# A change to a kernel

A Trainium2 kernel in raw Bass. Each change is traced through the code before it is run; then its result is given, and at the end why.

## The inputs

From the reference program:

~~~python
D_MODEL = 2048
BATCH = 1
SEQ = 256
DEPTH = 1
CHUNK = 64
MIX_WIDTH = D_MODEL
POOL_WIDTH = MIX_WIDTH // 2
POOL_WINDOWS = (2, 4, 8, 16)
POOL_GROUP = POOL_WIDTH // len(POOL_WINDOWS)
HGRN_WIDTH = MIX_WIDTH - POOL_WIDTH
HGRN_HEAD_DIM = 128
HGRN_HEADS = HGRN_WIDTH // HGRN_HEAD_DIM
IN_WIDTH = POOL_WIDTH + 4 * HGRN_WIDTH
D_FF = 4 * D_MODEL
EPS = 1e-6
GRID_W = 64
CTX_LEN = 256
N_MIXERS = 3
N_MOD = 6
NEG_INF = -1e30
D_FF_2 = 5632
FFN_CONV = 3
CHUNK_2 = 128
A_WIDTH = 2 * D_MODEL
A_GROUPS = 16
NA_HEADS = 16
NA_HEAD_DIM = D_MODEL // NA_HEADS
NA_KH_MAX = 8
NA_KW = 16
RNN_WIDTH = D_MODEL
RNN_HEADS = 16
RNN_HEAD_DIM = RNN_WIDTH // RNN_HEADS
RNN_CONV = 4
RG_C = 8.0
N_A_LAYERS = (DEPTH + N_MIXERS - 1) // N_MIXERS
N_B_LAYERS = (DEPTH + N_MIXERS - 2) // N_MIXERS
N_C_LAYERS = (DEPTH + N_MIXERS - 3) // N_MIXERS
_drawn_inputs = setup_inputs
def setup_inputs(seed=0):
    out = dict(first_inputs(seed))
    for name, value in second_inputs(seed + 1).items():
        if name != "x":
            out[name + "_2"] = value
    return out
def setup_inputs(seed=0):
    import zlib
    import numpy as np
    out = dict(_drawn_inputs(seed))
    spreads = {}
    factors = {'pool_b': 4.947,
     'ada_b_2': 2.673,
     'ffn_conv_b_2': 7.666,
     'a_g_v_2': 3.61,
     'a_b_s_2': 2.764}
    for name, (base, spread) in spreads.items():
        noise = np.random.default_rng([zlib.crc32(name.encode()), seed]).standard_normal(out[name].shape)
        drawn = base * np.exp(spread * noise) if base else spread * noise
        out[name] = jnp.asarray(drawn.astype(out[name].dtype))
    for name, factor in factors.items():
        out[name] = (out[name] * factor).astype(out[name].dtype)
    return out
~~~

## The kernel

This version passes the check below. Parts that the changes do not touch are left out, as marked.

~~~python
import concourse.bass as bass
from concourse import mybir
from contextlib import ExitStack
F32 = mybir.dt.float32
F32R = mybir.dt.float32r
I32 = mybir.dt.int32
ACT = mybir.ActivationFunctionType
ALU = mybir.AluOpType
AX = mybir.AxisListType
P = 128
T = 256
D = 2048
KT = D // P
NC = 512
MT = NC // P
UK = 2
UW = UK * NC
RING = 4
# ... lines 19 to 34 left out
G_MLP = 14
G_AV = G_MLP + 32
G_AU = G_AV + 8
G_FF = G_AU + 16
G_FT = G_FF + 24
G_DT = G_FT + 6
GROUPS = G_DT + 4
DTU = 6
UNITS = GU * G_DT + 4 * DTU
VECS = 6
ADA_PER_GROUP = 4
ADA_PER_VEC = 32
H_A, H_F = 16, 24
S_X, S_MIX, S_X1, S_MLP, S_X2, S_ATT, S_END = range(7)
# ... lines 49 to 55 stand in the diff
def units_of(j):
    return DTU if j >= G_DT else GU
def ada_tile(j, i):
    if j in (G_AV - 1, G_AV):
        return None
    if j > G_AV:
        j -= 2
    if not G_MLP <= j < G_MLP + VECS * 8:
# ... lines 64 to 66 left out
def build(nc, xt, wstream, astream, adab, gains, rows, gvrow, cwp, bsp, wsT, poolw, poolp, lbl, masks, corr,
          eye_in, out):
    ctx = ExitStack()
    with ctx:
        ctx.enter_context(nc.sbuf_tensor("slab", [P, SPAN // 4], F32))
# ... lines 72 to 80 left out
        sem = lambda n: ctx.enter_context(nc.semaphore(n))
        KB = 1024
        raw = place("raw", region(16 * KB), [P, RING, UW])
        whi = place("whi", region(16 * KB), [P, RING, UW], F32R)
        wlo = place("wlo", region(16 * KB), [P, RING, UW], F32R)
        xs = place("xs", region(32 * KB), [P, KT, 2 * T], F32R)
# ... lines 87 to 94 left out
        xn = place("xn", o_t, [P, 3, 2, T])
# ... lines 96 to 98 left out
        t1 = place("t1", o_t + 6 * KB, [P, 2, NC])
# ... lines 100 to 141 left out
        mod = place("mod", region(VECS * 64), [P, VECS, KT])
        part = place("part", region(VECS * 128), [P, VECS, 2, KT])
        geff = place("geff", region(64), [P, KT])
        asum = place("asum", region(64), [P, KT])
        eye_back = place("eye_back", region(512), [P, P])
        eye = place("eye", region(512), [P, P])
# ... lines 148 to 155 left out
        msum = place("msum", region(32), [P, 2, 3])
        var = place("var", region(64), [P, 7, 2])
        sd = place("sd", region(64), [P, 7, 2])
        rs = place("rs", region(64), [P, 7, 2])
# ... lines 160 to 167 left out
        bank = [ctx.enter_context(nc.psum_tensor(f"bank{i}", [P, NC], F32)) for i in range(4)]
        mis = [ctx.enter_context(nc.psum_tensor(f"mis{i}", [P, NC], F32)) for i in range(4)]
# ... lines 170 to 184 left out
        lo_ready = sem("lo_ready")
        unit_used = sem("unit_used")
        bank_free = sem("bank_free")
# ... lines 188 to 205 left out
        gx_ready = sem("gx_ready")
        x_new = sem("x_new")
        ss_ready = sem("ss_ready")
        var_ready = sem("var_ready")
# ... lines 210 to 215 stand in the diff
        rsb_made = sem("rsb_made")
        rsb_ready = sem("rsb_ready")
        xs_hi = sem("xs_hi")
        xs_lo = sem("xs_lo")
# ... lines 220 to 225 stand in the diff
        mix_hi = sem("mix_hi")
        mix_lo = sem("mix_lo")
        h_sg = sem("h_sg")
        h_ff = sem("h_ff")
# ... lines 230 to 256 left out
        dve_step = sem("dve_step")
# ... lines 258 to 260 left out
        def same_bank_before(hf, it):
            if it >= 3:
                return item(hf, it - 2)
            return item(0, ITEMS - 3 + it) if hf else None
# ... lines 265 to 271 stand in the diff
            return ap.rearrange("p (a t) -> p a t", a=2)
        def sum_bank(j, b):
            if j < G_FF:
                return bank[2 * (j % 2) + b]
            return (bank, mis)[j % 2][b]
        def evac_at(j):
            if j == G_DT:
                return first_unit(j) + 10
# ... lines 280 to 282 left out
        def _(sp):
            def unit(n):
                if n >= RING:
                    sp.wait_ge(lo_ready, n - RING + 1)
# ... lines 287 to 363 left out
        def _(pe):
            def feature_unit(kt0, n, first, last, pb, second=None, middle=None):
                pe.wait_ge(lo_ready, n + 1)
                slot = n % RING
                for k in range(UK):
                    if middle and k:
                        middle()
                    if second and k:
                        pe.wait_ge(*second)
                    for m in range(MT):
                        o = bank[pb + m // 2][:, (m % 2) * T:(m % 2 + 1) * T]
                        c = slice(k * NC + m * P, k * NC + (m + 1) * P)
                        h, l = xs[:, kt0 + k, 0:T], xs[:, kt0 + k, T:2 * T]
                        st = first and k == 0 and m % 2 == 0
                        sp_ = last and k == UK - 1
                        pe.matmul(o, whi[:, slot, c], h, start=st, stop=False, skip_group_check=True)
# ... lines 380 to 390 stand in the diff
                        pe.matmul(banks[m][:, :], whi[:, slot, c], xs[:, kt0 + k, :], start=first and k == 0, stop=False,
                                  skip_group_check=True)
                    for k in range(UK):
                        c = slice(k * NC + m * P, k * NC + (m + 1) * P)
                        mm = pe.matmul(banks[m][:, 0:T], wlo[:, slot, c], xs[:, kt0 + k, 0:T], start=False,
                                       stop=last and k == UK - 1, skip_group_check=True)
                mm.then_inc(unit_used, 1)
            def token_unit(src, kt0, n, first, last, banks, second=None, middle=None):
                pe.wait_ge(lo_ready, n + 1)
                slot = n % RING
                for k in range(UK):
                    if middle and k:
                        middle()
                    if second and k:
                        pe.wait_ge(*second)
                    c = slice(k * NC, (k + 1) * NC)
                    for b in range(2):
# ... lines 408 to 412 left out
                        mm = pe.matmul(o, h, wlo[:, slot, c], start=False, stop=last and k == UK - 1)
                mm.then_inc(unit_used, 1)
            def token_half(src, kt0, n, last, o, b):
                slot = n % RING
                h = slice(b * P, (b + 1) * P)
                l = slice(T + b * P, T + (b + 1) * P)
                for k in range(UK):
# ... lines 420 to 422 left out
                    mm = pe.matmul(o, src[:, kt0 + k, h], wlo[:, slot, c], start=False, stop=last and k == UK - 1)
                return mm
            def last_unit(src, kt0, n, banks):
                pe.wait_ge(lo_ready, n + 1)
                token_half(src, kt0, n, True, banks[0], 0).then_inc(half_ready, 1)
                token_half(src, kt0, n, True, banks[1], 1).then_inc(unit_used, 1)
            def group(j, src, token=True, wait=None, between=None, by_halves=False, second=None, middle=None):
                n, units = first_unit(j), units_of(j)
                if j >= 2:
                    pe.wait_ge(bank_free, 2 * j if j == G_FF else 2 * j - 2)
                for u in range(units):
                    if wait:
                        pe.wait_ge(*wait(u))
                    if by_halves and u == units - 1:
                        last_unit(src, UK * u, n + u, [sum_bank(j, b)[:, :] for b in range(2)])
# ... lines 438 to 445 stand in the diff
                    if between:
                        between(u)
# ... lines 448 to 462 stand in the diff
                            src = x[:, b, (2 * i + k) * P:(2 * i + k + 1) * P]
# ... lines 464 to 470 stand in the diff
                        return (xs_lo, 8 * z + u + 1) if u else (piece_lo, z + 1)
                    return (xs_lo, 16 + 7 * (z - 2) + u) if u else (tile_lo, 2 * (z - 2) + 1)
# ... lines 473 to 483 stand in the diff
                for m in range(MT):
                    for b in range(2):
                        mm = pe.transpose(mis[pair + m // 2][:, (m % 2) * T + b * P:(m % 2) * T + (b + 1) * P],
                                          t1[:, b, m * P:(m + 1) * P], eye[:, :])
                    if m % 2:
                        mm.then_inc(tr_done, 1)
            def level(hf, it):
                m, b = LEVELS[it - 1], mis[it % 2]
# ... lines 492 to 494 left out
                if m == P:
                    for h in range(4):
                        mm = pe.matmul(b[:, h * P:(h + 1) * P], kk[:, h * T:h * T + P], qe[:, h * T + P:(h + 1) * T],
                                       start=True, stop=True)
                else:
                    pe.wait_ge(h_both, hf * (len(LEVELS) - 1) + it)
                    for h in range(4):
                        k = slice(h * P, (h + 1) * P)
                        mm = pe.matmul(b[:, k].rearrange("p (n m) -> p n m", m=m), kc[:, it % 2, k],
                                       halves(qe[:, h * T:(h + 1) * T], m)[:, :, 1, :], start=True, stop=True)
                mm.then_inc(h_sc, 1)
            def diagonal(hf):
# ... lines 507 to 509 left out
                for s in range(8):
                    h, tt = s // 2, s % 2
                    mm = pe.matmul(mis[2 + tt][:, h * P:(h + 1) * P], kk[:, h * T + tt * P:h * T + (tt + 1) * P],
                                   qq[:, 4 * hf + h, tt * P:(tt + 1) * P], start=True, stop=True)
                mm.then_inc(h_sc, 1)
            def turn():
                pe.wait_ge(h_evac, 2 * ITEMS)
                pe.wait_ge(bank_free, 12)
                for c in range(2):
                    mm = pe.matmul(mis[c][:, :], eye_back[:, :], vv[:, 1, c * NC:(c + 1) * NC], start=True, stop=True)
                mm.then_inc(h_turn, 1)
            def weigh():
                pe.wait_ge(h_turned, 2)
                for hh in range(HEADS):
# ... lines 524 to 528 left out
                    mm = pe.matmul(mis[2 + hf][:, c], sc[:, hf, 1, h, :], v[1], start=False, stop=True)
# ... lines 530 to 540 left out
            def heads_to_features(hf):
                pe.wait_ge(h_y, hf + 1)
                pe.wait_ge(mix_t, 4)
                for hh in range(4 * hf, 4 * hf + 4):
                    for b in range(2):
                        mm = pe.transpose(mis[hh // 2][:, (hh % 2) * T + b * P:(hh % 2) * T + (b + 1) * P],
# ... lines 547 to 549 left out
            def busy(times, operand):
                for _ in range(times):
                    pe.matmul(mis[3][:, 0:P], operand[:, :], operand[:, :], start=True, stop=True)
            def rs_row():
                pe.wait_ge(rsw_ready, 1)
                for b in range(2):
                    mm = pe.matmul(mis[3][:, b * P:(b + 1) * P], rsw[:, b, :], eye[:, :], start=True, stop=True)
# ... lines 557 to 565 left out
            for j in range(G_OUT):
                def between(u, j=j):
                    if (j, u) == (0, 7):
                        rs_row()
                    if (j, u) in work:
                        hf, it = work[(j, u)]
                        level(hf, it) if it else diagonal(hf)
                    if (j, u) == (6, 1):
                        turn()
                    if (j, u) == (6, 3):
                        weigh()
                    if (j, u) == (8, 5):
                        pool()
                    if (j, u) == (9, 6):
                        heads_to_features(0)
                group(j, xs, token=j in (4, 5, 8, 9), wait=normed(0), between=between,
                      second=None if j else (xs_lo, 1), middle=None if j else entering(0))
            for i in range(2 * GU):
                g, u = i // (GU // 2) % 2, i % (GU // 2) + i // GU * (GU // 2)
                if u == 0:
                    pe.wait_ge(bank_free, 2 * (G_OUT + g) - 2)
# ... lines 587 to 590 left out
            for g in (2, 3):
                group(G_OUT + g, hs, by_halves=g == 3)
            pe.wait_ge(mix_lo, 8)
            busy(12, eye)
            enter(1)
            for q in range(4):
# ... lines 597 to 609 stand in the diff
                        if g == 0 and u == 2:
# ... lines 611 to 620 stand in the diff
                    pe.wait_ge(tok_ready, H_A + g)
                for b in range(2):
                    for s in range(2):
                        mm = pe.matmul(mis[b][:, s * T:(s + 1) * T], ws[:, 2 * g + s, :], vs[:, b, s * T:(s + 1) * T],
                                       start=True, stop=True)
                mm.then_inc(mixs_ready, 1)
            for half in range(2):
                for p in range(4):
                    g = 4 * half + p
                    def between(u, p=p, g=g):
                        if u == 2 and p:
                            pe.wait_ge(hid_lo, 2 * (H_A + g - 1))
                            hidden_to_features(H_A + g - 1, 2)
                        if u == 4:
                            if not g:
                                pe.wait_ge(ws_arrived, 16 * 8)
                            spatial(g)
                    group(G_AU + 8 * half + p, xs, wait=normed(2), between=between)
                for g in range(4):
                    def between(u, g=g):
                        if g == 0 and u == 2:
                            pe.wait_ge(hid_lo, 2 * (H_A + 4 * half + 3))
# ... lines 643 to 649 stand in the diff
                for p in range(ups):
                    group(G_FF + 12 * c + p, xs, token=False, wait=normed(3),
                          between=entering(3) if c == 0 and p == 0 else None,
                          second=None if c or p else (tile_lo, 4))
                if c < 2:
                    for g in range(4):
                        group(G_FF + 12 * c + ups + g, hs, wait=lambda u: (hid_lo, 2 * (H_F + 4 * c) + u + 1))
            hid = lambda u: (hid_lo, 2 * (H_F + 8) + u + 1)
            for i in range(2 * DTU):
                g, u = (i // 4 % 2, i % 4) if i < 8 else ((i - 8) // 2, 4 + i % 2)
                j = G_DT + g
                if u == 0:
                    pe.wait_ge(bank_free, 2 * j - 2)
                pe.wait_ge(*hid(u))
                token_unit(hs, UK * u, first_unit(G_DT) + i, u == 0, u == DTU - 1, [sum_bank(j, b) for b in range(2)])
            group(G_DT + 2, hs, wait=hid)
            j = G_DT + 3
            pe.wait_ge(bank_free, 2 * j - 2)
            for u in range(2):
                token_unit(hs, UK * u, first_unit(j) + u, u == 0, False, [sum_bank(j, b) for b in range(2)])
            for u in range(2, DTU):
                pe.wait_ge(lo_ready, first_unit(j) + u + 1)
                mm = token_half(hs, UK * u, first_unit(j) + u, u == DTU - 1, sum_bank(j, 0)[:, :], 0)
# ... lines 673 to 676 left out
        def _(act):
            steps, cells, squares = [0], [0], [0]
            def link(ins):
                ins.then_inc(act_step, 1)
                steps[0] += 1
                act.wait_ge(act_step, steps[0])
# ... lines 683 to 690 left out
            def split(n):
                if n >= UNITS:
                    return
                slot = n % RING
                act.wait_ge(raw_arrived[slot], 16 * (n // RING + 1))
                if n >= RING:
                    act.wait_ge(unit_used, n - RING + 1)
                act.activation(whi[:, slot, :], raw[:, slot, :], ACT.Copy).then_inc(hi_ready, 1)
            def body(j, evac, after=None, done=0, last=True):
                units = units_of(j)
# ... lines 701 to 708 left out
                act.activation(cell(), one[:, :], ACT.Sqrt)
            def sums_read(s):
                act.activation(cell(), one[:, :], ACT.Copy).then_inc(ss_ready, 1)
            def root(s):
                act.wait_ge(var_ready, s + 1)
# ... lines 714 to 720 stand in the diff
                    act.wait_ge(xs_lo, 16 + 7 * (z - 2) + i - 2)
                for k in range(2):
                    t = 2 * i + k
                    ins = act.activation(t1[:, i % 2, k * T:(k + 1) * T], mis[i % 4][:, k * T:(k + 1) * T], ACT.Identity,
                                         scale=geff[:, t:t + 1], bias=mod[:, 2 * (z - 2), t:t + 1])
                ins.then_inc(tm_ready, 1)
            def scaled_features(z, j, after):
                for i in range(8):
                    act.wait_ge(xt_done, 8 * z + i + 1)
                    for k in range(2):
                        t = 2 * i + k
                        ins = act.activation(xs[:, t, 0:T], mis[bank_of(z, i, k)][:, k * T:(k + 1) * T], ACT.Copy,
                                             scale=gain[:, z, t:t + 1])
                        if (i, k) == (0, 0):
                            ins.then_inc(piece_hi, 1)
                    ins.then_inc(xs_hi, 1)
# ... lines 737 to 765 stand in the diff
                    act.activation(hs[:, tile + 2 * m:tile + 2 * m + 2, 0:T], tiles(mis[pair + m][:, :]), ACT.Copy
                                   ).then_inc(hid_hi, 1)
            def prep(hf):
                act.wait_ge(bank_free, 4 * hf + 4)
# ... lines 770 to 799 left out
            def mix_heads(i):
                act.wait_ge(h_tr, i + 1)
                for k in range(2):
                    hh = 2 * i + k
                    ins = act.activation(hs[:, 8 + hh, 0:T], mis[i][:, k * T:(k + 1) * T], ACT.Copy,
                                         scale=pp[:, 2, hh:hh + 1])
# ... lines 806 to 1061 left out
        def _(dve):
            steps = [0]
            def link(ins):
                ins.then_inc(dve_step, 1)
                steps[0] += 1
                dve.wait_ge(dve_step, steps[0])
            def split(n):
                if n >= UNITS:
                    return
                slot = n % RING
                dve.wait_ge(hi_ready, n + 1)
                dve.tensor_tensor(wlo[:, slot, :], raw[:, slot, :], whi[:, slot, :].bitcast(F32), ALU.subtract
                                  ).then_inc(lo_ready, 1)
# ... lines 1075 to 1081 left out
            def body(j, evac, after=None, done=0, keep_back=0, before=None):
                units = units_of(j)
# ... lines 1084 to 1094 left out
            def ada_take(v, behind):
                dve.wait_ge(ada_used, (v + 1) * ADA_PER_VEC)
                dve.wait_ge(lo_ready, behind + 1)
                link(dve.tensor_tensor(asum[:, :], part[:, v, 0, :], part[:, v, 1, :], ALU.add))
                dve.tensor_tensor(mod[:, v, :], asum[:, :], ab[:, v, :], ALU.add).then_inc(mod_ready, 1)
            def variance(s, w, parts=None):
                dve.wait_ge(ss_ready, s + 1)
                dve.tensor_reduce(var[:, s, :], ssq[:, s, :, 0:w] if parts is None else parts, AX.X, ALU.add
                                  ).then_inc(var_ready, 1)
            def inverse(s):
                dve.wait_ge(sd_ready, s + 1)
# ... lines 1106 to 1113 stand in the diff
                ins.then_inc(xn_ready, 1)
            def normed_sum(s, c, w):
                for b in range(2):
                    o = x[:, b, c:c + w]
                    ins = dve.scalar_tensor_tensor(out=o, in0=acc[:, b, c:c + w], scalar=rs[:, s, b:b + 1], in1=o,
                                                   op0=ALU.mult, op1=ALU.add)
# ... lines 1120 to 1128 stand in the diff
                                  xs[:, 2 * i:2 * i + 2, 0:T].bitcast(F32), ALU.subtract).then_inc(xs_lo, 1)
            def scaled_lo(z, i):
                for k in range(2):
                    t = 2 * i + k
                    if (i, k) == (0, 0):
                        dve.wait_ge(piece_hi, z + 1)
                    else:
                        dve.wait_ge(xs_hi, 8 * z + i + 1)
                    ins = dve.scalar_tensor_tensor(out=xs[:, t, T:2 * T], in0=mis[bank_of(z, i, k)][:, k * T:(k + 1) * T],
                                                   scalar=gain[:, z, t:t + 1], in1=xs[:, t, 0:T].bitcast(F32),
                                                   op0=ALU.mult, op1=ALU.subtract)
# ... lines 1140 to 1160 stand in the diff
                    c = slice(tile + 2 * m, tile + 2 * m + 2)
                    dve.tensor_tensor(hs[:, c, T:2 * T], tiles(mis[pair + m][:, :]), hs[:, c, 0:T].bitcast(F32),
                                      ALU.subtract).then_inc(hid_lo, 1)
            def prep(hf):
                dve.wait_ge(h_sg, hf + 1)
# ... lines 1166 to 1219 left out
            def pooled(part):
# ... lines 1221 to 1234 left out
                for g, w in enumerate(WINDOWS):
                    s = (sa, sb_)[g % 2]
                    o = uu[:, 2 * g:2 * g + 2, PAD:]
                    ins = dve.scalar_tensor_tensor(out=o, in0=s[:, 2 * g:2 * g + 2, PAD:], scalar=1.0 / w, in1=o,
# ... lines 1239 to 1263 left out
            def norm_heads(hf):
# ... lines 1265 to 1267 left out
                for b in range(2):
                    o = oo[:, b, hf * NC:(hf + 1) * NC].rearrange("p (h e) -> p h e", e=HD)
                    ins = dve.tensor_tensor(o, o, hv[:, b, h4].rearrange("p (h o) -> p h o", o=1).to_broadcast([P, 4, HD]),
                                            ALU.mult)
                ins.then_inc(h_y, 1)
            def heads_lo(i):
                dve.wait_ge(mix_hi, 5 + i)
                for k in range(2):
                    hh = 2 * i + k
                    ins = dve.scalar_tensor_tensor(out=hs[:, 8 + hh, T:2 * T], in0=mis[i][:, k * T:(k + 1) * T],
# ... lines 1278 to 1280 left out
            def bounds():
# ... lines 1282 to 1285 left out
                dve.tensor_tensor(lb2[:, 1, :], lb2[:, 1, :], lbm[:, :], ALU.subtract).then_inc(lb_s, 1)
                dve.wait_ge(lb_s, 2)
                link(dve.tensor_tensor(lbm[:, :], lb2[:, 0, :], lb2[:, 1, :], ALU.add))
                link(dve.reciprocal(lbm[:, :], lbm[:, :]))
                link(dve.tensor_tensor(lbt[:, :], lb2[:, 0, :], lbm[:, :], ALU.mult))
                link(dve.tensor_scalar(oml[:, :], lbt[:, :], -1.0, 1.0, ALU.mult, ALU.add))
            dve.memset(ones[:, :], 1.0)
            dve.memset(eps[:, :], EPS)
            dve.memset(one[:, :], 1.0).then_inc(cst, 1)
# ... lines 1295 to 1301 stand in the diff
            def scaled_out(j):
                dve.wait_ge(rsb_ready, 1)
                dve.wait_ge(bank_free, 2 * j)
                dve.wait_ge(unit_used, evac_at(j))
                f = rsb[:, :].rearrange("p (o t) -> p o t", o=1).to_broadcast([P, 2, T])
                for b in range(2):
                    dve.tensor_tensor(dsts[j](b), tiles(bank[2 * (j % 2) + b][:, :]), f, ALU.mult).then_inc(bank_free, 1)
# ... lines 1309 to 1356 left out
            def take_mix(g):
                j = G_OUT + g
                for b in range(2):
# ... lines 1360 to 1362 left out
                    dve.tensor_tensor(acc[:, b, g * NC:(g + 1) * NC], bank[2 * (j % 2) + b][:, :],
                                      gmix[:, g * NC:(g + 1) * NC], ALU.mult).then_inc(bank_free, 1)
# ... lines 1365 to 1382 left out
            inverse(S_MIX)
            dve.wait_ge(bank_free, 2 * G_MLP)
            def joined(i):
                if i < 2:
# ... lines 1387 to 1393 stand in the diff
                    o = acc[:, b, g * NC:(g + 1) * NC]
                    if q:
                        ins = dve.tensor_tensor(o, bank[2 * (j % 2) + b][:, :], o, ALU.add)
                    else:
                        ins = dve.tensor_copy(o, bank[2 * (j % 2) + b][:, :])
                    ins.then_inc(bank_free, 1)
            def take_mlp(j, g):
                k = slice(g * NC, (g + 1) * NC)
                if g < 3:
                    dve.wait_ge(unit_used, evac_at(j))
                for b in range(2):
                    if g == 3 and b == 0:
                        dve.wait_ge(half_ready, 2)
                    elif g == 3:
                        dve.wait_ge(unit_used, evac_at(j))
# ... lines 1409 to 1412 left out
                for b in range(2):
                    dve.wait_ge(y_ready, 2 * g + b + 1)
                    dve.tensor_tensor(acc[:, b, k], t1[:, b, :], gmlp[:, k], ALU.mult).then_inc(z_ready, 1)
# ... lines 1416 to 1422 left out
            for q in range(4):
                for p in range(4):
                    j, hg = G_MLP + 8 * q + p, 4 * q + p
# ... lines 1426 to 1433 left out
                for g in range(4):
                    j = G_MLP + 8 * q + 4 + g
                    def after(i, j=j, q=q, g=g):
                        if i == 3 and g == 0:
                            hidden_lo(4 * q + 3, 12, 2)
                        if g == 3 and i == 4:
# ... lines 1440 to 1443 left out
                            if q == 3:
                                dve.scalar_tensor_tensor(out=geff[:, :], in0=mod[:, 1, :], scalar=1.0, in1=gain[:, 2, :],
                                                         op0=ALU.add, op1=ALU.mult)
                    body(j, (lambda: take_mlp(j, g)) if q == 3 else (lambda: add_up(j, q, g)), after=after,
                         keep_back=2 if q == 3 and g == 3 else 0)
            inverse(S_MLP)
# ... lines 1450 to 1471 stand in the diff
            dve.wait_ge(ssv_ready, 1)
            dve.tensor_reduce(rv[:, :], ssv[:, :, :], AX.X, ALU.add).then_inc(var_v, 1)
            dve.wait_ge(sd_v, 1)
            link(dve.reciprocal(rv[:, :], rv[:, :]))
            def scaled_v(g):
# ... lines 1477 to 1479 left out
                for b in range(2):
                    ins = dve.scalar_tensor_tensor(out=vs[:, b, :], in0=vtok[:, b, g * NC:(g + 1) * NC],
                                                   scalar=rv[:, b:b + 1], in1=gvb[:, :], op0=ALU.mult, op1=ALU.mult)
                ins.then_inc(vs_ready, 1)
            def spatial_gate(j, g):
                dve.wait_ge(mixs_ready, g + 1)
                dve.wait_ge(tr_done, 2 * (H_A + g))
                for b in range(2):
                    dve.wait_ge(bank_free, 2 * j + b + 1)
                    for s in range(2):
                        c = slice(s * T, (s + 1) * T)
                        ins = dve.scalar_tensor_tensor(out=t1[:, b, c], in0=mis[b][:, c],
# ... lines 1492 to 1505 left out
            def gated(j, g, gate, squared):
# ... lines 1507 to 1510 left out
                for b in range(2):
                    o = x[:, b, g * NC:(g + 1) * NC]
                    dve.wait_ge(bank_free, 2 * j + b + 1)
                    ins = dve.tensor_tensor(o, o, t0[:, b, :], ALU.add)
# ... lines 1515 to 1533 left out
                        dve.wait_ge(gate_arrived[0], 16)
                    body(j, (lambda: gated_last(j, g, gate2)) if half and g == 3 else (lambda: gated(j, g, gate2, half)),
                         after=after, keep_back=2 if half and g == 3 else 0)
            dve.scalar_tensor_tensor(out=geff[:, :], in0=mod[:, 3, :], scalar=1.0, in1=gain[:, 3, :],
                                     op0=ALU.add, op1=ALU.mult)
# ... lines 1539 to 1545 stand in the diff
                    dve.wait_ge(zl_ready, (2 * pair + (1 if off else 0)) * MT + m + 1)
                    ins = dve.tensor_tensor(z, (bank, mis)[j % 2][m][:, 0:T], z, ALU.add)
                    if m % 2:
                        ins.then_inc(bank_free, 1)
            def taps(b, j, pair, off):
                dve.wait_ge(zt_ready, pair * 4 + (b + 1 + (2 if off else 0)))
                for tap in (0, 2):
                    for m in range(2):
# ... lines 1554 to 1556 left out
                        ins = dve.scalar_tensor_tensor(out=o, in0=zs[:, j % 2, 2 * b + m, s:s + T - 1],
# ... lines 1558 to 1635 left out
    def units(w, cols, rows=None):
# ... lines 1637 to 1712 left out
~~~

## The check

Each version is built for the chip and then run in the instruction-level simulator with its race detector on. The run must end, and the outputs must be finite and agree with the reference within bounds. A version can fail by a data race, a semaphore race, a deadlock, NaN or inf, wrong values, a read of memory that it has not written, or a refusal by the build. The simulator fills memory that was never written with NaN and refuses most reads of bytes that still belong to an earlier tile.

## Change 1, to the kernel above

~~~diff
--- before.py
+++ after.py
@@ -49,7 +49,7 @@
 SQ_MIX, SQ_MLP = 4, 16
 OUT_ACT = 768
 X_PARTS = ((0, T), (T, 2 * T), (2 * T, 4 * T), (4 * T, 6 * T), (6 * T, 8 * T))
-AHEAD = (2, 3, 2, 3)
+AHEAD = 2
 ROW_MIX, ROW_MLP, ROW_END, ROW_C = range(4)
 def first_unit(j):
     return j * GU if j <= G_DT else G_DT * GU + (j - G_DT) * DTU
@@ -210,6 +210,7 @@
         sd_ready = sem("sd_ready")
         rs_ready = sem("rs_ready")
         xn_ready = sem("xn_ready")
+        xn_first = sem("xn_first")
         xt_done = sem("xt_done")
         tm_ready = sem("tm_ready")
         rsw_ready = sem("rsw_ready")
@@ -220,6 +221,7 @@
         piece_hi = sem("piece_hi")
         piece_lo = sem("piece_lo")
         tile_t = sem("tile_t")
+        tile_again = sem("tile_again")
         tile_hi = sem("tile_hi")
         tile_lo = sem("tile_lo")
         mix_t = sem("mix_t")
@@ -265,7 +267,9 @@
         def span_at(l):
             return 4 * T - 2 * (4 * T // LEVELS[l])
         def bank_of(z, i, k):
-            return 3 if z < 2 and (i, k) == (0, 1) else i % 4
+            return 3 if (i, k) == (0, 1) else i % 4
+        def again(k):
+            return mis[2] if k else bank[2]
         def halves(ap, m):
             return ap.rearrange("p (n s m) -> p n s m", s=2, m=m)
         def tiles(ap):
@@ -380,11 +384,22 @@
                         pe.matmul(o, whi[:, slot, c], l, start=False, stop=False, skip_group_check=True)
                         mm = pe.matmul(o, wlo[:, slot, c], h, start=False, stop=sp_, skip_group_check=True)
                 mm.then_inc(unit_used, 1)
-            def wide_unit(kt0, n, first, last, banks, second=None):
+            def opening_unit(kt0, n, banks, second):
                 pe.wait_ge(lo_ready, n + 1)
                 slot = n % RING
-                if second:
-                    pe.wait_ge(*second)
+                for k in range(UK):
+                    if k:
+                        pe.wait_ge(*second)
+                    for m in range(MT):
+                        c = slice(k * NC + m * P, k * NC + (m + 1) * P)
+                        pe.matmul(banks[m][:, :], whi[:, slot, c], xs[:, kt0 + k, :], start=k == 0, stop=False,
+                                  skip_group_check=True)
+                        mm = pe.matmul(banks[m][:, 0:T], wlo[:, slot, c], xs[:, kt0 + k, 0:T], start=False, stop=False,
+                                       skip_group_check=True)
+                mm.then_inc(unit_used, 1)
+            def wide_unit(kt0, n, first, last, banks):
+                pe.wait_ge(lo_ready, n + 1)
+                slot = n % RING
                 for m in range(MT):
                     for k in range(UK):
                         c = slice(k * NC + m * P, k * NC + (m + 1) * P)
@@ -438,8 +453,10 @@
                     elif token:
                         token_unit(src, UK * u, n + u, u == 0, u == units - 1, [sum_bank(j, b) for b in range(2)],
                                    None if u else second, (lambda u=u: middle(u)) if middle else None)
+                    elif j >= G_FF and second and u == 0:
+                        opening_unit(UK * u, n + u, (bank, mis)[j % 2], second)
                     elif j >= G_FF:
-                        wide_unit(UK * u, n + u, u == 0, u == units - 1, (bank, mis)[j % 2], None if u else second)
+                        wide_unit(UK * u, n + u, u == 0, u == units - 1, (bank, mis)[j % 2])
                     else:
                         feature_unit(UK * u, n + u, u == 0, u == units - 1, 2 * (j % 2),
                                      None if u else second, (lambda u=u: middle(u)) if middle else None)
@@ -448,15 +465,21 @@
             def to_features(z, i):
                 if z == 0:
                     pe.wait_ge(x_arrived[i if i < 2 else i // 2 + 1], 16)
+                elif (z, i) == (3, 0):
+                    pe.wait_ge(xn_first, 1)
                 else:
                     pe.wait_ge(xn_ready, 8 * (z - 1) + i + 1)
                 if i == 3 and z < 2:
                     pe.wait_ge(xs_lo, 8 * z + 1)
+                elif i == 3:
+                    pe.wait_ge(tile_lo, 2 * (z - 2) + 2)
                 if i >= 4 and z < 2:
                     pe.wait_ge(xs_lo, 8 * z + i - 3)
-                elif i >= 4:
-                    pe.wait_ge(tm_ready, 7 * (z - 2) + i - 4) if i > 4 else pe.wait_ge(tile_t, 2 * (z - 2) + 2)
+                elif i > 4:
+                    pe.wait_ge(tm_ready, 7 * (z - 2) + i - 4)
                 for k in range(2):
+                    if (z, i, k) == (3, 0, 1):
+                        pe.wait_ge(xn_ready, 8 * (z - 1) + 1)
                     for b in range(2):
                         o = mis[bank_of(z, i, k)][:, k * T + b * P:k * T + (b + 1) * P]
                         if z < 2:
@@ -464,7 +487,15 @@
                         else:
                             src = xn[:, i % 3, b, k * P:(k + 1) * P]
                         mm = pe.transpose(o, src, eye[:, :])
-                mm.then_inc(xt_done, 1)
+                    if z >= 2 and i == 0:
+                        mm.then_inc(tile_t, 1)
+                        if k == 0:
+                            pe.wait_ge(bank_free, 2 * (G_AV, G_FF)[z - 2])
+                        for b in range(2):
+                            mm = pe.transpose(again(k)[:, b * P:(b + 1) * P], xn[:, 0, b, k * P:(k + 1) * P], eye[:, :])
+                        mm.then_inc(tile_again, 1)
+                if z < 2 or i:
+                    mm.then_inc(xt_done, 1)
             def normed(z):
                 def wait(u):
                     if z < 2:
@@ -473,11 +504,16 @@
                 return wait
             def entering(z):
                 def between(u):
-                    if u + AHEAD[z] < 8:
-                        to_features(z, u + AHEAD[z])
+                    if u + AHEAD < 8:
+                        to_features(z, u + AHEAD)
                 return between
+            def after_first(z):
+                def middle(u):
+                    if 0 < u < 8 - AHEAD:
+                        to_features(z, u + AHEAD)
+                return middle
             def enter(z):
-                for i in range(AHEAD[z]):
+                for i in range(AHEAD):
                     to_features(z, i)
             def hidden_to_features(hg, pair):
                 pe.wait_ge(tok_ready, hg + 1)
@@ -597,13 +633,14 @@
                 for p in range(4):
                     j, hg = G_MLP + 8 * q + p, 4 * q + p
                     def between(u, q=q, p=p, hg=hg):
-                        if q == 0 and p == 0:
-                            entering(1)(u)
+                        if (q, p, u) == (0, 0, 0):
+                            to_features(1, AHEAD)
                         if u == 2 and p:
                             if hg >= 3:
                                 pe.wait_ge(hid_lo, 2 * (hg - 2))
                             hidden_to_features(hg - 1, 2 * ((hg - 1) % 2))
-                    group(j, xs, wait=normed(1), between=between, second=None if hg else (xs_lo, 9))
+                    group(j, xs, wait=normed(1), between=between, second=None if hg else (xs_lo, 9),
+                          middle=None if hg else after_first(1))
                 for g in range(4):
                     j = G_MLP + 8 * q + 4 + g
                     def between(u, q=q, g=g):
@@ -611,10 +648,14 @@
                             pe.wait_ge(hid_lo, 2 * (4 * q + 2))
                             hidden_to_features(4 * q + 3, 2)
                     group(j, hs, wait=lambda u: (hid_lo, 8 * q + u + 1), between=between, by_halves=q == 3 and g == 3)
-            busy(27, eye)
+            busy(25, eye)
             enter(2)
             for g in range(8):
-                group(G_AV + g, xs, wait=normed(2), second=None if g else (tile_lo, 2), middle=None if g else entering(2))
+                def between(u, g=g):
+                    if (g, u) == (0, 0):
+                        to_features(2, AHEAD)
+                group(G_AV + g, xs, wait=normed(2), between=between, second=None if g else (tile_lo, 2),
+                      middle=None if g else after_first(2))
             def spatial(g):
                 pe.wait_ge(vs_ready, g + 1)
                 if g:
@@ -643,7 +684,7 @@
                             hidden_to_features(H_A + 4 * half + 3, 2)
                     group(G_AU + 8 * half + 4 + g, hs, wait=lambda u: (hid_lo, 2 * (H_A + 4 * half) + u + 1),
                           between=between, by_halves=half == 1 and g == 3)
-            busy(16, eye)
+            busy(15, eye)
             enter(3)
             for c in range(3):
                 ups = 8 if c < 2 else 6
@@ -714,7 +755,7 @@
                 act.activation(sd[:, s, :], var[:, s, :], ACT.Sqrt, bias=eps[:, :], scale=1.0 / D
                                ).then_inc(sd_ready, 1)
             def feature_tmp(z, i):
-                act.wait_ge(xt_done, 8 * z + i + 1)
+                act.wait_ge(xt_done, 16 + 7 * (z - 2) + i)
                 if i == 2:
                     act.wait_ge(tile_lo, 2 * (z - 2) + 2)
                 elif i > 2:
@@ -737,29 +778,17 @@
                     after(i)
                     if 2 <= i < 2 + RING:
                         split(first_unit(j) + RING + i - 2)
-            def features(z, j, first=None):
-                act.wait_ge(xt_done, 8 * z + 1)
+            def features(z, j):
                 for k in range(2):
-                    o = t1[:, 0, k * T:(k + 1) * T]
-                    act.activation(o, mis[0][:, k * T:(k + 1) * T], ACT.Identity, scale=geff[:, k:k + 1],
-                                   bias=mod[:, 2 * (z - 2), k:k + 1]).then_inc(tile_t, 1)
                     act.wait_ge(tile_t, 2 * (z - 2) + k + 1)
-                    act.activation(xs[:, k, 0:T], o, ACT.Copy).then_inc(tile_hi, 1)
-                late = 1 if z == 2 else 0
-                for i in range(8):
-                    if z == 2 and i:
-                        feature_tmp(z, i)
-                    elif 0 < i < 7:
-                        feature_tmp(z, i + 1)
-                    if i:
-                        act.wait_ge(tm_ready, 7 * (z - 2) + i)
-                        act.activation(xs[:, 2 * i:2 * i + 2, 0:T], tiles(t1[:, i % 2, :]), ACT.Copy).then_inc(xs_hi, 1)
-                    if i == 0 and z == 3:
-                        feature_tmp(z, 1)
-                    if first:
-                        first(i)
-                    if 2 + late <= i < 2 + late + RING:
-                        split(first_unit(j) + RING + i - 2 - late)
+                    act.activation(xs[:, k, 0:T], mis[bank_of(z, 0, k)][:, k * T:(k + 1) * T], ACT.Identity,
+                                   scale=geff[:, k:k + 1], bias=mod[:, 2 * (z - 2), k:k + 1]).then_inc(tile_hi, 1)
+                for i in range(1, 8):
+                    feature_tmp(z, i)
+                    act.wait_ge(tm_ready, 7 * (z - 2) + i)
+                    act.activation(xs[:, 2 * i:2 * i + 2, 0:T], tiles(t1[:, i % 2, :]), ACT.Copy).then_inc(xs_hi, 1)
+                    if 3 <= i < 3 + RING:
+                        split(first_unit(j) + RING + i - 3)
             def hidden_hi(hg, tile, pair):
                 for m in range(2):
                     act.wait_ge(tr_done, 2 * hg + m + 1)
@@ -1106,8 +1135,19 @@
                 dve.reciprocal(rs[:, s, :], sd[:, s, :]).then_inc(rs_ready, 1)
                 dve.wait_ge(rs_ready, s + 1)
             def normalised(z, s, i):
-                if i >= 3:
-                    dve.wait_ge(xt_done, 8 * z + i - 2)
+                if i == 3:
+                    dve.wait_ge(tile_again, 2 * (z - 2) + 2)
+                elif i > 3:
+                    dve.wait_ge(xt_done, 16 + 7 * (z - 2) + i - 3)
+                if (z, i) == (3, 0):
+                    for k in range(2):
+                        c = slice(k * P, (k + 1) * P)
+                        for b in range(2):
+                            ins = dve.tensor_scalar(xn[:, 0, b, c], x[:, b, c], rs[:, s, b:b + 1], None, ALU.mult)
+                        if k == 0:
+                            ins.then_inc(xn_first, 1)
+                    ins.then_inc(xn_ready, 1)
+                    return
                 for b in range(2):
                     ins = dve.tensor_scalar(xn[:, i % 3, b, :], x[:, b, i * T:(i + 1) * T], rs[:, s, b:b + 1], None,
                                             ALU.mult)
@@ -1120,9 +1160,12 @@
                 return ins
             def first_lo(z):
                 for k in range(2):
+                    o = t1[:, 0, k * T:(k + 1) * T]
+                    dve.wait_ge(tile_again, 2 * (z - 2) + k + 1)
+                    link(dve.tensor_scalar(o, again(k)[:, 0:T], geff[:, k:k + 1],
+                                           mod[:, 2 * (z - 2), k:k + 1], ALU.mult, ALU.add))
                     dve.wait_ge(tile_hi, 2 * (z - 2) + k + 1)
-                    dve.tensor_tensor(xs[:, k, T:2 * T], t1[:, 0, k * T:(k + 1) * T], xs[:, k, 0:T].bitcast(F32),
-                                      ALU.subtract).then_inc(tile_lo, 1)
+                    dve.tensor_tensor(xs[:, k, T:2 * T], o, xs[:, k, 0:T].bitcast(F32), ALU.subtract).then_inc(tile_lo, 1)
             def features_lo(z, i):
                 dve.wait_ge(xs_hi, 16 + 7 * (z - 2) + i)
                 dve.tensor_tensor(xs[:, 2 * i:2 * i + 2, T:2 * T], tiles(t1[:, i % 2, :]),
@@ -1140,21 +1183,27 @@
                     if (i, k) == (0, 0):
                         ins.then_inc(piece_lo, 1)
                 ins.then_inc(xs_lo, 1)
-            def features(z, piece, j, first=None, then=None, lead=3, late=0, kept=0):
-                for i in range(lead):
+            def scaled_features(z, piece, j, then):
+                for i in range(AHEAD):
                     piece(i)
                 for i in range(8):
-                    if first:
-                        first(i)
-                    first_lo(z) if z >= 2 and i == 0 else (scaled_lo if z < 2 else features_lo)(z, i)
-                    if then:
-                        then(i)
-                    if i + lead < 8:
-                        piece(i + lead)
-                    if i < kept:
-                        split(first_unit(j) + RING + i - kept)
-                    if 2 + late <= i < 2 + late + RING:
-                        split(first_unit(j) + RING + i - 2 - late)
+                    scaled_lo(z, i)
+                    then(i)
+                    if i + AHEAD < 8:
+                        piece(i + AHEAD)
+                    if 2 <= i < 2 + RING:
+                        split(first_unit(j) + RING + i - 2)
+            def features(z, piece, j):
+                for i in range(AHEAD):
+                    piece(i)
+                first_lo(z)
+                piece(AHEAD)
+                for i in range(1, 8):
+                    features_lo(z, i)
+                    if i + AHEAD < 8:
+                        piece(i + AHEAD)
+                    if i < 3 + RING:
+                        split(first_unit(j) + 1 + i)
             def hidden_lo(hg, tile, pair):
                 for m in range(2):
                     dve.wait_ge(hid_hi, 2 * hg + m + 1)
@@ -1295,7 +1344,7 @@
             link(dve.memset(sc[:, :, :, :, :], 0.0))
             split(0)
             dve.wait_ge(gain_arrived, 16)
-            features(0, lambda i: None, 0, then=lambda i: split(1 + i) if i < 3 else None)
+            scaled_features(0, lambda i: None, 0, lambda i: split(1 + i) if i < 3 else None)
             dsts = {0: lambda b: fg[:, 2 * b:2 * b + 2, :], 1: lambda b: qq[:, 2 * b:2 * b + 2, :],
                     2: lambda b: fg[:, 4 + 2 * b:6 + 2 * b, :], 3: lambda b: qq[:, 4 + 2 * b:6 + 2 * b, :],
                     6: lambda b: uu[:, 2 * b:2 * b + 2, PAD:], 7: lambda b: uu[:, 4 + 2 * b:6 + 2 * b, PAD:]}
@@ -1387,7 +1436,7 @@
                     normed_sum(S_MIX, i * T, T).then_inc(xn_ready, 1)
                 elif i % 2 == 0:
                     normed_sum(S_MIX, i * T, NC).then_inc(xn_ready, 2)
-            features(1, joined, G_MLP, first=lambda i: split(first_unit(G_MLP) + RING - 1) if i == 0 else None)
+            scaled_features(1, joined, G_MLP, lambda i: split(first_unit(G_MLP) + RING - 1) if i == 1 else None)
             def add_up(j, q, g):
                 dve.wait_ge(unit_used, evac_at(j))
                 for b in range(2):
@@ -1450,22 +1499,25 @@
             dve.wait_ge(ss_ready, S_X2 + 1)
             dve.wait_ge(bank_free, 2 * G_AV)
             link(dve.tensor_reduce(msum[:, :, :], sum3[:, :, :, :], AX.X, ALU.add))
-            v = var[:, S_X2, :].rearrange("p (b o) -> p b o", o=1)
-            r = rs[:, S_MLP, :].rearrange("p (b o) -> p b o", o=1)
-            link(dve.tensor_tensor(v, msum[:, :, 1:2], r, ALU.mult))
-            link(dve.tensor_tensor(v, v, msum[:, :, 2:3], ALU.add))
-            link(dve.tensor_tensor(v, v, r, ALU.mult))
-            dve.tensor_tensor(var[:, S_X2, :], var[:, S_X2, :], var[:, S_X1, :], ALU.add).then_inc(var_ready, 1)
+            for b in range(2):
+                ins = dve.scalar_tensor_tensor(out=var[:, S_X2, b:b + 1], in0=msum[:, b, 1:2], scalar=rs[:, S_MLP, b:b + 1],
+                                               in1=msum[:, b, 2:3], op0=ALU.mult, op1=ALU.add)
+            link(ins)
+            for b in range(2):
+                v = var[:, S_X2, b:b + 1]
+                ins = dve.scalar_tensor_tensor(out=v, in0=v, scalar=rs[:, S_MLP, b:b + 1], in1=var[:, S_X1, b:b + 1],
+                                               op0=ALU.mult, op1=ALU.add)
+            ins.then_inc(var_ready, 1)
             def joined_normalised(i):
                 if i == 0:
                     link(normed_sum(S_MLP, 0, T))
                     inverse(S_X2)
-                elif i == 1:
-                    link(normed_sum(S_MLP, T, T))
-                elif i % 2 == 0:
+                elif i < 6:
+                    link(normed_sum(S_MLP, i * T, T))
+                elif i == 6:
                     link(normed_sum(S_MLP, i * T, NC))
                 normalised(2, S_X2, i)
-            features(2, joined_normalised, G_AV, lead=2, late=1, kept=2)
+            features(2, joined_normalised, G_AV)
             for g in range(8):
                 body(G_AV + g, None, done=RING if g == 0 else 0,
                      after=lambda i: ada_take(3, first_unit(G_AV + 1) + RING + i) if (g, i) == (1, 7) else None)
@@ -1539,7 +1591,7 @@
             variance(S_ATT, 4)
             inverse(S_ATT)
             dve.wait_ge(gx_ready, 8)
-            features(3, lambda i: normalised(3, S_ATT, i), G_FF, kept=2)
+            features(3, lambda i: normalised(3, S_ATT, i), G_FF)
             def sums_of_parts(j, pair, off):
                 for m in range(MT):
                     z = zs[:, j % 2, m, :]
~~~

### Trace

1. Hunks in order.
- `AHEAD` becomes 2 for every z.
- New semaphores `xn_first`, `tile_again`.
- `bank_of` sends (0,1) to `mis[3]` for all z; `again(k)` is `bank[2]` (k=0) or `mis[2]` (k=1).
- `opening_unit` added; `wide_unit` loses `second`; `group` uses it for u=0 of G_FF.
- `to_features`: new waits; for z≥2, i=0, PE increments `tile_t`, transposes again, increments `tile_again`, skips `xt_done`.
- `after_first` added; MLP and AV groups use it; `busy` counts change.
- ACT `feature_tmp`, `features`: `xt_done` renumbered; `xs` written from PSUM; splits at i=3..6.
- DVE `normalised`, `first_lo`, `features`, `scaled_features`; a split moves; variance rewritten; `joined_normalised` re-cut.

2. Counts. `xt_done`: 16 after z=0,1, then 7 per z. `feature_tmp(2,1)` waits 17, (2,7) 23, (3,1) 24, (3,7) 30: exact. `normalised(z,i>3)` waits for tile i-3, the last reader of `xn` slot i%3: (2,4) waits 17. i=3 waits `tile_again` 2 (z=3: 4), after the last slot-0 read. `tile_t`, `tile_hi`, `tile_again`, `tile_lo` each gain 2 per z. For (3,0), `xn_first` sits on the second k=0 write and `xn_ready` on the last k=1 write, so each instruction carries one increment; PE waits 17 before k=1.

3. Do ACT and DVE meet in one bank for i=0? ACT reads `mis[0]` then `mis[3]`; DVE reads `bank[2]` then `mis[2]`. PE writes `mis[0]`, `bank[2]`, `mis[3]`, `mis[2]`, each read only after its increment. The Trainium skill, "PSUM — Partial Sum Buffer", states that two engines on one bank × quadrant collide; these four banks are distinct. DVE reads one PSUM tensor input with SBUF pointer scalars, which is legal.

4. Overwrites of `mis` by later tiles, z≥2. i=2 (`mis[2]`) waits `xn_ready` from `piece(2)`, issued after `first_lo` linked its read. i=3 (`mis[3]`) waits `tile_lo` +2, which follows `tile_hi` +2, ACT's read. i=4 (`mis[0]`) lost its `tile_t` wait. It waits `xn_ready` from `piece(4)`, issued after DVE waited `tile_hi`, so ACT's read is done. i>4 waits `tm_ready` of i-4. No gap here.

5. `bank[2]` as scratch, z=2. G_MLP=14, G_AV=46, G_FF=70. PE waits `bank_free` 92, covering all groups through 45. Group 46 uses `bank[0:2]`; group 47 writes `bank[2]` long after PE waited `tile_lo` 1, which follows DVE's linked read. Ordered.

6. `bank[2]` as scratch, z=3. PE waits `bank_free` 140. Group 70 is even, so `opening_unit` gets `bank[0..3]`. Its wait is `tile_lo` 16-independent: `2 * (z - 2) + 1` = 3. `tile_lo` 3 follows DVE's linked read of `bank[2]`, so the `start=True` matmul at m=2 overwrites only consumed data. Each bank gets `start` once, at k=0 on the full 512 columns; k=1 waits `tile_lo` 4 and accumulates. The sums are the same as before.

7. Does `mis[3]` clash with `busy` or with group 71? `busy` precedes `enter` on PE, and its columns are 0:128, never read. Group 71 writes `mis` after its predecessor waited `xs_lo` 30 (u=7), which follows ACT's last `feature_tmp`. Ordered.

8. `t1` slot 0, written by DVE in `first_lo`. ACT's `feature_tmp(z,2)` overwrites it after `tile_lo` +2. Among the earlier readers: for z=2, DVE's `take_mlp` reads `t1` and increments `z_ready`; for z=3, PE transposes read `t1` before the `tile_again` increments, and matmuls complete in order per "TensorE: Matmul & The Clock Gate". DVE's new write waits `tile_again`, which follows `xn_ready` and `inverse`, downstream of linked DVE work. ACT's earlier writes to `t1` were likely consumed before DVE's new write. `xn` occupies `o_t` to 6 KB, `t1` starts there: no overlap.

9. `geff` read by DVE after a DVE write with no increment. For z=3 the write precedes `variance` and `inverse`, whose `rs_ready` wait is on a later DVE instruction; for z=2 links intervene. `mod[:, 2]` was written with `mod_ready` earlier still. Both are behind a same-engine wait.

10. Hi/lo values. ACT writes hi as F32R into SBUF directly; DVE computes x·geff+mod with two roundings and subtracts hi, so hi+lo equals DVE's fp32 value within an ulp. The variance is (m1·r+m2)·r+var[S_X1], unchanged; the two b writes are disjoint and the second pass follows `link(ins)`. Inputs all start at partition 0. `var[:, S_X1]` is read as before. `joined_normalised` covers columns 0..5T singly and 6T..8T at i=6; all 8T once.

11. DVE split order. Old: kept units F+2, F+3, then F+4..F+7. New: i=1..6 gives F+2..F+7, same sequence, so `lo_ready` counts hold.

12. Deadlock, z=2. PE: `enter` (i=0,1) needs `piece(0)`, `piece(1)`. Unit F needs `tile_lo` 1, 2 and `lo_ready` F+1, split earlier. `between(0)` transposes i=2 after `piece(2)`. u=1 waits `xs_lo` 17 from `features_lo(1)`; its middle needs `piece(3)`, next on DVE. Then split F+2, whose `hi_ready` comes from the left-out ACT body; it needs only `unit_used` F-1. u=2 needs `features_lo(2)`, middle `piece(4)` waiting `xt_done` 17. DVE split F+4 at i=3 needs ACT's split at i=3, waiting `unit_used` F+1, met. ACT i=4 needs tile 4, made in u=2. Split F+7 at i=6 needs `unit_used` F+4; u=6 needs `lo_ready` F+7 from i=5. No cycle.

13. Deadlock, z=3. `entering(3)` runs after each unit: tile u+2. u=1 needs `xs_lo` 24, and `lo_ready` F+2 split earlier. Tile 3 needs `piece(3)`, after `features_lo(1)`. u=2 needs split F+2 (i=1) and `features_lo(2)`, needing tile 2, made after u=0. ACT split F+4 at i=3 needs unit F done; F+7 at i=6 needs u=3 done, while ACT i=6 needs tile 6, made after u=4, which needs `lo_ready` F+5 from DVE i=3. Met. `feature_tmp(i>2)` waits `xs_lo` of i-2, behind.

14. Deadlock, z=1. Split F+3 moves after `scaled_lo(1)`. u=0 needs `piece_lo` 2 and `xs_lo` 9; tile 2 needs `joined(2)`, issued after i=0. u=1 needs `xs_lo` 10; tile 3 waits `xn_ready` 4 (joined(2) adds 2). Splits run F+3, then F+4 at i=2, in order. ACT's hi of F+3 lies in left-out lines; it needs only `unit_used` F. Tile 4 (in u=2) needs `joined(4)` at DVE i=2, before split F+4, whose ACT half at i=2 waits for u=0. Progress holds.

15. Build. Two more semaphores, no new buffers. An ACT Identity with pointer scale and bias into F32R combines forms already legal for that engine's SBUF write. The total semaphore count cannot be formed from the printed lines.

16. Weighing. No printed line yields a race, cycle or changed value. The riskiest new access is the scratch use of `bank[2]` just before `opening_unit` starts group G_FF there; `pe.wait_ge(bank_free, 2 * (G_AV, G_FF)[z - 2])` closes it before and the `tile_lo` 3 wait after. The removed i=4 wait is covered through `xn_ready`. The version is forecast to pass.

Verdict before the run: it passes the check (chance of passing: 72 in 100).

### Result

The version passed the check. It also gave the right result on a Trainium2 chip.

## Why change 1 passed

A near version failed with a data race:

~~~text
PsumBankConflict: PSUM bank conflict (core 0): DVE READ(mis0) and the earlier Activation READ(mis0) both use PSUM bank 4, partitions 0-31, and nothing orders them: the earlier instruction is Activation instruction #613 and engine DVE is only synchronized with Activation instructions through #611.
Prior Instruction I-17445 : ACT Activation wait:S[xt_first]>=1 out=[dt.float32r@xs_52_set:[[8192, 128], [1, 256]]] in=[dt.float32@mis0_set:[[512, 128], [1, 256]], dt.float32@mod_101_set:[[96, 128], [1, 1]], dt.float32@geff_103_set:[[16, 128], [1, 1]], 0] func=ActivationFunctionType.Identity  update:S[tile_hi]++1
[cut]
~~~

From that version to this one (the hunks that bear on the fault; 4 others are left out):

~~~diff
--- before.py
+++ after.py
@@ -268,4 +269,6 @@
         def bank_of(z, i, k):
             return 3 if (i, k) == (0, 1) else i % 4
+        def again(k):
+            return mis[2] if k else bank[2]
         def halves(ap, m):
             return ap.rearrange("p (n s m) -> p n s m", s=2, m=m)
@@ -485,7 +488,13 @@
                             src = xn[:, i % 3, b, k * P:(k + 1) * P]
                         mm = pe.transpose(o, src, eye[:, :])
-                    if z >= 2 and (i, k) == (0, 0):
-                        mm.then_inc(xt_first, 1)
-                mm.then_inc(xt_done, 1)
+                    if z >= 2 and i == 0:
+                        mm.then_inc(tile_t, 1)
+                        if k == 0:
+                            pe.wait_ge(bank_free, 2 * (G_AV, G_FF)[z - 2])
+                        for b in range(2):
+                            mm = pe.transpose(again(k)[:, b * P:(b + 1) * P], xn[:, 0, b, k * P:(k + 1) * P], eye[:, :])
+                        mm.then_inc(tile_again, 1)
+                if z < 2 or i:
+                    mm.then_inc(xt_done, 1)
             def normed(z):
                 def wait(u):
@@ -772,8 +781,5 @@
             def features(z, j):
                 for k in range(2):
-                    if k == 0:
-                        act.wait_ge(xt_first, z - 1)
-                    else:
-                        act.wait_ge(xt_done, 8 * z + 1)
+                    act.wait_ge(tile_t, 2 * (z - 2) + k + 1)
                     act.activation(xs[:, k, 0:T], mis[bank_of(z, 0, k)][:, k * T:(k + 1) * T], ACT.Identity,
                                    scale=geff[:, k:k + 1], bias=mod[:, 2 * (z - 2), k:k + 1]).then_inc(tile_hi, 1)
@@ -1154,9 +1162,6 @@
                 for k in range(2):
                     o = t1[:, 0, k * T:(k + 1) * T]
-                    if k == 0:
-                        dve.wait_ge(xt_first, z - 1)
-                    else:
-                        dve.wait_ge(xt_done, 8 * z + 1)
-                    link(dve.tensor_scalar(o, mis[bank_of(z, 0, k)][:, k * T:(k + 1) * T], geff[:, k:k + 1],
+                    dve.wait_ge(tile_again, 2 * (z - 2) + k + 1)
+                    link(dve.tensor_scalar(o, again(k)[:, 0:T], geff[:, k:k + 1],
                                            mod[:, 2 * (z - 2), k:k + 1], ALU.mult, ALU.add))
                     dve.wait_ge(tile_hi, 2 * (z - 2) + k + 1)
~~~

The tightest place is tile 0 of z=2 and z=3, which both ACT (hi) and DVE (lo) need from PSUM.

In the near version both engines read `mis[bank_of(z, 0, k)]`. For k=0 that is `mis[0]`, and both waited only on `xt_first`. The message names ACT's I-17445, a 256-column read of `mis0` updating `tile_hi`. The DVE side is cut; it is likely the `tensor_scalar` in `first_lo`, which precedes `dve.wait_ge(tile_hi, ...)`, so nothing orders the two reads.

The rule comes from the Trainium skill, "PSUM — Partial Sum Buffer": two engines on one bank × quadrant collide, reads against reads included. The message agrees. The near version on a chip: not run.

The passing version transposes the tile twice. ACT reads `mis[0]` and `mis[3]` after `tile_t`. DVE reads `again(k)[:, 0:T]`, that is `bank[2]` and `mis[2]`, after `tile_again`. `scaled_lo` still shares banks with ACT, but first waits on `piece_hi` or `xs_hi`.

Borrowing `bank[2]` is fenced by `pe.wait_ge(bank_free, 2 * (G_AV, G_FF)[z - 2])` (92, 140) before the transposes. Afterwards PE waits on `tile_lo` 1 or 3, which follows DVE's linked read, before any group writes that bank.

The trace in hindsight. Step 3 decided it: ACT and DVE read four distinct banks. Steps 5 and 6 closed the reuse of `bank[2]`, though step 16 ranked that above the shared read that broke the near version.

Step 7, "columns are 0:128, never read": `feature_tmp` reads `mis[3]` columns 0:256 at i=3 and 7, after transposes overwrite them.

Step 10, "columns 0..5T singly": i=0..5 cover 0 to 6T.

Step 6, "The sums are the same as before": the terms are the same, but `opening_unit` adds the `wlo` product of k=0 before the `whi` product of k=1, where `wide_unit` adds both `whi` products first, so the fp32 rounding may differ.

Steps 8, 9, 12, 13 and 14 rested on left-out lines (ACT's earlier `t1` writes, the `ada_take` call that writes `mod[:, 2]`, ACT's splits of F+2 and F+3). Step 15's F32R legality was an inference from two printed forms. The pass settles these and the semaphore total.

To carry over. When a change lets ScalarE and VectorE both read a transposed tile from PSUM, list the bank each reads: where the two reads share a quadrant, they need different banks, or one must wait on the other's completion, even for two reads. For a borrowed bank, check the wait before its write and the wait before its owner reuses it.
